# A change to a kernel

A Trainium2 kernel in Tile. Each change is traced through the code before it is run; then its result is given, and at the end why.

## The inputs

From the reference program:

~~~python
D_MODEL = 1024
BATCH = 1
SEQ = 256
DEPTH = 4
N_MIXERS = 3
PLE_DIM = 256
D_FF = 4 * D_MODEL
EPS = 1e-6
NEG_INF = -1e30
S5_GROUP = 16
S5_GROUPS = D_MODEL // S5_GROUP
S5_STATE = 64
S5_CHUNK = 128
FOX_HEADS = 16
FOX_HEAD_DIM = D_MODEL // FOX_HEADS
FOX_IN = 3 * D_MODEL + FOX_HEADS
Q_BLOCK = 128
GLA_HEADS = 4
GLA_KD = D_MODEL // 2
GLA_VD = D_MODEL
GLA_DK = GLA_KD // GLA_HEADS
GLA_DV = GLA_VD // GLA_HEADS
GLA_RANK = 16
GLA_GATE_NORM = 16.0
GLA_CHUNK = 64
GLA_IN = 2 * GLA_KD + 2 * GLA_VD + GLA_RANK
N_A = (DEPTH + 2) // 3
N_B = (DEPTH + 1) // 3
N_C = DEPTH // 3
kernel_name = "hybrid_s5_fox_gla_trunk"
_drawn_inputs = setup_inputs
def setup_inputs(seed: int = 0) -> dict:
    key = jax.random.key(seed)
    ks = iter(jax.random.split(key, 40))
    f32 = jnp.float32
    def nrm(shape, scale):
        return jax.random.normal(next(ks), shape, f32) * scale
    def gain(shape):
        return 1.0 + nrm(shape, 0.02)
    D = D_MODEL
    inputs = {}
    inputs['x'] = nrm((BATCH, SEQ, D), 1.0)
    inputs['p'] = nrm((DEPTH, BATCH, SEQ, PLE_DIM), 1.0)
    inputs['norm_mix'] = gain((DEPTH, D))
    inputs['norm_mlp'] = gain((DEPTH, D))
    inputs['norm_ple'] = gain((DEPTH, D))
    inputs['s5_w_in'] = nrm((N_A, D, D), D ** -0.5)
    inputs['s5_lam_re'] = -0.5 + nrm((N_A, S5_GROUPS, S5_STATE), 0.01)
    inputs['s5_lam_im'] = (math.pi * jnp.arange(S5_STATE, dtype=f32))[None, None, :] + nrm((N_A, S5_GROUPS, S5_STATE), 0.01)
    inputs['s5_log_dt'] = jax.random.uniform(next(ks), (N_A, S5_GROUPS), f32, minval=math.log(1e-3), maxval=math.log(1e-1))
    inputs['s5_b_re'] = nrm((N_A, S5_GROUPS, S5_STATE, S5_GROUP), (2 * S5_GROUP) ** -0.5)
    inputs['s5_b_im'] = nrm((N_A, S5_GROUPS, S5_STATE, S5_GROUP), (2 * S5_GROUP) ** -0.5)
    inputs['s5_c_re'] = nrm((N_A, S5_GROUPS, S5_GROUP, S5_STATE), (S5_STATE) ** -0.5)
    inputs['s5_c_im'] = nrm((N_A, S5_GROUPS, S5_GROUP, S5_STATE), (S5_STATE) ** -0.5)
    inputs['s5_d'] = nrm((N_A, D), 1.0)
    inputs['s5_w_glu'] = nrm((N_A, D, 2 * D), D ** -0.5)
    inputs['s5_w_out'] = nrm((N_A, D, D), D ** -0.5)
    inputs['fox_w_in'] = nrm((N_B, D, FOX_IN), D ** -0.5)
    inputs['fox_b_f'] = jax.random.uniform(next(ks), (N_B, FOX_HEADS), f32, minval=1.0, maxval=5.0)
    inputs['fox_w_out'] = nrm((N_B, D, D), D ** -0.5)
    inputs['gla_w_in'] = nrm((N_C, D, GLA_IN), D ** -0.5)
    inputs['gla_w_g2'] = nrm((N_C, GLA_RANK, GLA_KD), GLA_RANK ** -0.5)
    inputs['gla_b_g'] = nrm((N_C, GLA_KD), 0.1)
    inputs['gla_norm'] = gain((N_C, GLA_VD))
    inputs['gla_w_out'] = nrm((N_C, GLA_VD, D), GLA_VD ** -0.5)
    inputs['mlp_w1'] = nrm((DEPTH, D, D_FF), D ** -0.5)
    inputs['mlp_w2'] = nrm((DEPTH, D_FF, D), D_FF ** -0.5)
    inputs['ple_proj'] = nrm((DEPTH, PLE_DIM, D), PLE_DIM ** -0.5)
    inputs['ple_gate'] = nrm((DEPTH, D, D), D ** -0.5)
    inputs['final_norm'] = gain((D,))
    return inputs
def setup_inputs(seed=0):
    import zlib
    import numpy as np
    out = dict(_drawn_inputs(seed))
    spreads = {}
    factors = {'norm_mix': 3.358,
     'norm_ple': 8.0,
     's5_lam_re': 8.0,
     'gla_b_g': 4.121,
     'gla_norm': 8.0,
     'final_norm': 2.745}
    for name, (base, spread) in spreads.items():
        noise = np.random.default_rng([zlib.crc32(name.encode()), seed]).standard_normal(out[name].shape)
        drawn = base * np.exp(spread * noise) if base else spread * noise
        out[name] = __import__('jax').numpy.asarray(drawn.astype(out[name].dtype))
    for name, factor in factors.items():
        out[name] = (out[name] * factor).astype(out[name].dtype)
    return out
~~~

## The kernel

This version passes the check below. Parts that the changes do not touch are left out, as marked.

~~~python
import math
from contextlib import contextmanager, nullcontext
import concourse.bass as bass
import concourse.tile as tile
from concourse import mybir
from concourse.masks import make_identity
from concourse._compat import with_exitstack
F32 = mybir.dt.float32
F32R = mybir.dt.float32r
BF16 = mybir.dt.bfloat16
AF = mybir.ActivationFunctionType
ALU = mybir.AluOpType
AX = mybir.AxisListType
PSUM = bass.MemoryType.PSUM
T, D, FF, DEPTH = 256, 1024, 4096, 4
EPS = 1e-6
UK = 2
BUFS = {"raw": 3, "wh": 4, "wl": 4, "x4": 4, "m4": 6, "win": 1, "c4": 6, "qo": 2, "tm": 3, "s2": 10, "a2": 4, "wt": 4, "g2": 2, "bx": 1,
        "acc": 3, "wk": 3, "po": 1, "mk": 1}
FIRST = """i0 w2 w3 r0 x0 f2 w4 o0 j2 P0 s0 k0 w5 u1 w6 d0 e0 y0 r1 i1 f3 x1 t0 o1 j3 k1 g0 u2 w7 l0 P1 d1 s1 a0 p0 e1 y1 r2 i2 x2 t1 o2 k2 g1 u3 p1 p2 d2 p3 d3 l1 b0 l2 d4 a1
d5 s2 e2 y2 l3 b1 r3 i3 x3 t2 o3 k3 g2 l4 d6 a2 l5 d7 b2 s3 e3 y3 l6 l7 t3 g3 a3 b3"""
LATER = """D0 D2 D1 D3 c0 w0 w2 n0 z0 f0 q0 w1 z1 D4 D5 u0 w3 P0 u1 w4 D6 D7 d0 x0 s0 w5 d1 f1 q1 x1 e0 w6 y0 u2 s1 w7 t0 l0 g0 f2 x2 u3 P1 e1 q2 y1 l1 d2
s2 p0 p1 t1 g1 f3 x3 q3 p2 e2 y2 p3 d3 s3 a0 t2 g2 l2 d4 b0 l3 d5 a1 e3 l4 d6 b1 l5 d7 y3 a2 l6 t3 b2 l7 g3 a3 b3"""
MLP = "f0 f1 f2 s00 f3 s10 s20 s30 s01 s11 f4 s21 f5 s31 f6 s40 f7 s50 s60 s70 s41 s51 s61 s71"
def _turn():
    import numpy as np
    left, parts = 2.0 * math.pi, []
    for bits in (12, 12, 24):
        m, e = math.frexp(left)
        c = math.ldexp(round(m * 2 ** bits), e - bits)
        parts.append(float(np.float32(c)))
        left -= parts[-1]
    return parts
# ... lines 34 to 40 left out
class Trunk:
    def __init__(self, ctx, tc, A):
# ... lines 43 to 48 left out
        self.dram = pool("dram", bufs=1, space=bass.MemoryType.DRAM)
# ... lines 50 to 54 left out
        P = 128
        const = lambda name, shape, dt=F32: self.const.tile(shape, dt, name=name)
        self.lam = self.s5_load(0)
        self.gains = const("gains", [P, 3 * DEPTH + 1, 8])
        nc.sync.dma_start(self.gains, A["gains"])
        self.HH = [const(f"h{k}", [P, 2, T]) for k in range(4)]
        self.H = [self.HH[k // 2][:, k % 2] for k in range(8)]
        for k in range(4):
            if k == 2:
                self.raw0 = self.half(A["s5_w_in"][0], 0)
            nc.sync.dma_start(self.HH[k], A["xT"][k * 256:(k + 1) * 256, :].rearrange("(k p) t -> p k t", p=P))
        self.ident = const("ident", [P, P])
        make_identity(nc, self.ident)
        self.mhalf = const("mhalf", [P, 1])
        nc.gpsimd.memset(self.mhalf, -0.5)
        self.mean = const("mean", [P, 1])
        nc.gpsimd.memset(self.mean, 1.0 / D)
        self.ones = const("ones", [P, P])
        nc.gpsimd.memset(self.ones, 1.0)
        self.blk = const("blk", [P, 2])
        nc.gpsimd.affine_select(self.blk[:, 0:1], self.ones[:, :1], [[0, 1]], ALU.is_ge, 0.0, base=63, channel_multiplier=-1)
        nc.gpsimd.affine_select(self.blk[:, 1:2], self.ones[:, :1], [[0, 1]], ALU.is_ge, 0.0, base=-64, channel_multiplier=1)
        self.nblk = const("nblk", [P, 2])
        nc.scalar.mul(self.nblk, self.blk, -1.0)
        self.eye16 = const("eye16", [P, 16])
        eyes = const("eyes", [P, 64])
        nc.vector.tensor_tensor(eyes, self.ident[:, 0:64], self.ident[:, 64:128], ALU.add)
        nc.vector.tensor_tensor(eyes[:, 0:32], eyes[:, 0:32], eyes[:, 32:64], ALU.add)
        nc.vector.tensor_tensor(self.eye16, eyes[:, 0:16], eyes[:, 16:32], ALU.add)
        self.zero = const("zero", [1, 512], BF16)
        nc.gpsimd.memset(self.zero, 0.0)
        self.halfpi = const("halfpi", [P, 1])
        nc.gpsimd.memset(self.halfpi, math.pi / 2)
        self.tms = [const(f"tm{i}", [P, 8, 4, 16]) for i in range(3)]
# ... lines 89 to 91 left out
    def in_order(self, *engines):
        traced = self.nc.cur_bb.bb.instructions
        before = traced[-1]
        yield
        start = next(k for k in reversed(range(len(traced))) if traced[k] is before) + 1
        for e in engines:
            last = None
            for i in [i for i in traced[start:] if i.engine == e]:
                if last is not None:
                    self.tc.add_manual_dep(i, last.name, mybir.DependencyInfo(mybir.DependencyClass.NoSync, mybir.DependencyReason.DATA), reason="in_order")
                last = i
    def masks(self):
        nc, P = self.nc, 128
        const = lambda name, shape, dt=F32: self.const.tile(shape, dt, name=name)
        self.far = const("far", [P, T])
        self.tc.keep_in_program_order(nc.gpsimd.memset(self.far, 0.0))
        nc.gpsimd.affine_select(self.far, self.far, [[-1, T]], ALU.is_ge, 1e30, base=128, channel_multiplier=1)
        self.causal = const("causal", [P, 4, 64], mybir.dt.int8)
# ... lines 110 to 113 left out
    def t2(self, name, shape=(128, 512), dt=F32, tag="s2"):
        return self.sc.tile(list(shape), dt, name=name, tag=tag, bufs=BUFS[tag])
    def a2(self, name, shape=(128, 512), dt=F32):
        return self.t2(name, shape, dt, "a2")
    def g2(self, name, shape=(128, 512), dt=F32):
        return self.t2(name, shape, dt, "g2")
    def f2(self, name, shape=(128, 2, T), dt=F32):
        return self.t2(name, shape, dt, "s2")
    def t4(self, name, shape=(128, 1024), dt=F32, tag="m4"):
        return self.sc.tile(list(shape), dt, name=name, tag=tag, bufs=BUFS[tag])
    def small(self, name, shape, dt=F32, bufs=2):
        return self.sm.tile(list(shape), dt, name=name, bufs=bufs)
    def psum(self, shape=(128, 512), tag="wk"):
        return self.pp.tile(list(shape), F32, name=tag, tag=tag, bufs=BUFS[tag])
    def ktiles(self, name, n=8, tag="x4"):
        return [self.t4(name, (128, 2, 2, T), F32R, tag) for _ in range(n // 2)]
    def raw(self, src, nk, nc_):
        raw = self.wp.tile([128, nk, nc_], F32, name="raw", tag="raw", bufs=BUFS["raw"])
        with self.tc.issue_after(self.raw_after.ins) if self.raw_after else nullcontext():
            self.last_unit = self.nc.sync.dma_start(raw, src.rearrange("(k p) n -> p k n", p=128))
        return raw
    def parts(self, raw, scale=None):
        nc = self.nc
        hi, lo = (self.wp.tile(list(raw.shape), F32R, name=n, tag=t, bufs=BUFS[t]) for n, t in (("whi", "wh"), ("wlo", "wl")))
        if scale is None:
            nc.scalar.copy(hi, raw)
            with self.tc.issue_after(self.lo_after[0].ins) if self.lo_after else nullcontext():
                self.last_lo = nc.vector.tensor_tensor(lo, raw, hi.bitcast(F32), ALU.subtract)
        else:
            nc.scalar.mul(hi, raw, scale)
            nc.vector.scalar_tensor_tensor(lo, raw, scale, hi.bitcast(F32), ALU.mult, ALU.subtract)
        return hi, lo
    def unit(self, src, nk, nc_, scale=None):
        return self.parts(self.raw(src, nk, nc_), scale)
    def units(self, w, nk, cb, scale=None):
        for k in range(0, nk, UK):
            yield k, self.unit(w[k * 128:(k + UK) * 128, cb * 512:(cb + 1) * 512], UK, 512, scale)
    def col(self, ps, x, hi, lo, first, last):
        mm = self.nc.tensor.matmul
        mm(ps, hi, x[:, 0], start=first, stop=False, skip_group_check=True)
        mm(ps, hi, x[:, 1], start=False, stop=False, skip_group_check=True)
        self.last_mm = mm(ps, lo, x[:, 0], start=False, stop=last, skip_group_check=True)
    def dense(self, x, w, evac, cbs=(0, 1), scale=None, mid=None, tags=("acc", "acc")):
        nk = 2 * len(x)
        i = 0
        for cb in cbs:
            ps = [self.psum((128, 2, T), tags[cb % 2]) for _ in range(2)]
            for k0, (hi, lo) in self.units(w, nk, cb, scale):
# ... lines 162 to 167 left out
    def pairs(self, ps, x, hi, lo, k, first, last):
        for n in range(4):
            s = slice(n * 128, (n + 1) * 128)
# ... lines 171 to 173 left out
    def wide(self, ps, x, hi, lo, k, first, last):
        mm = self.nc.tensor.matmul
        for n in range(4):
            s = slice(n * 128, (n + 1) * 128)
            v = [x[(k + i) // 2][:, (k + i) % 2] for i in range(UK)]
            for i in range(UK):
                mm(ps[n], hi[:, i, s], v[i], start=first and i == 0, stop=False, skip_group_check=True)
            for i in range(UK):
                self.last_mm = mm(ps[n][:, 0], lo[:, i, s], v[i][:, 0], start=False, stop=last and i == UK - 1, skip_group_check=True)
    def banks(self, tags):
        return [self.psum((128, 2, T), t) for t in tags]
    def summed(self, dst, ps):
        for i, p in enumerate(ps):
            self.nc.scalar.copy(dst[:, i], p[:, 1])
            self.nc.vector.tensor_tensor(dst[:, i], p[:, 0], dst[:, i], ALU.add)
        return dst
    def rows(self, x, w, cb, evac):
        mm = self.nc.tensor.matmul
        nk = 2 * len(x)
        ps = [self.psum(tag="acc") for _ in range(2)]
        for k0, (hi, lo) in self.units(w, nk, cb):
            for half in range(2):
                t = slice(half * 128, (half + 1) * 128)
# ... lines 197 to 213 left out
        ps = self.psum((128, 4, 128), tag)
# ... lines 215 to 236 left out
    def squares(self):
        nc = self.nc
        acc = None
        for k in range(4):
# ... lines 241 to 244 left out
            else:
                acc = sq
# ... lines 247 to 250 left out
        ps = self.psum((128, 2))
# ... lines 252 to 255 left out
    def inverse_root(self, ps, power=-0.5):
# ... lines 257 to 266 left out
        ps = self.psum((128, T))
# ... lines 268 to 379 left out
        ps = self.psum((16, T))
# ... lines 381 to 384 left out
    def fox(self, l):
        nc, A = self.nc, self.A
        NH, HD = 16, 64
# ... lines 388 to 399 left out
        cf = self.a2("cf", (NH, 2, T))
# ... lines 401 to 441 left out
        for cb in range(2):
# ... lines 443 to 445 left out
            for quad in range(2):
                hs = list(range(quad * 4, quad * 4 + 4))
                parts = [(0, hs), (1, hs[:2]), (1, hs[2:])]
# ... lines 449 to 451 left out
                po = self.psum((128, 2, T), "po")
# ... lines 453 to 457 left out
    def gla(self, l):
        nc, A = self.nc, self.A
        NH, DK, DV = 4, 128, 256
# ... lines 461 to 486 left out
        nc.scalar.activation(kd, last, AF.Exp, scale=1.0 / 16.0)
# ... lines 488 to 516 left out
        state = [self.a2("state", (128, 2, DV)) for b in range(2)]
        os = [[None, None], [None, None]]
        att = []
        for half in range(2):
# ... lines 521 to 529 left out
            att.append(at)
        for half in range(2):
            at = att[half]
            for b in range(2):
                po = self.psum((128, 2, DV))
                for c in range(2):
                    cs = slice(c * 64, (c + 1) * 64)
                    ts = slice(half * 128 + c * 64, half * 128 + (c + 1) * 64)
                    first = half == 0 and c == 0
                    final = half == 1 and c == 1
                    for hh in range(2):
                        h = 2 * b + hh
                        nc.tensor.matmul(po[cs, hh, :], at[cs, h, :], v[half][b][cs, hh * DV:(hh + 1) * DV], start=True, stop=first)
                        if not first:
                            nc.tensor.matmul(po[cs, hh, :], e1[:, h, ts], state[b][:, hh, :], start=False, stop=True)
                    if final:
                        continue
                    pu = self.psum((128, 2, DV))
# ... lines 548 to 551 left out
                    if first:
                        nc.vector.tensor_copy(state[b], pu)
                    else:
                        for hh in range(2):
                            nc.vector.scalar_tensor_tensor(state[b][:, hh, :], state[b][:, hh, :], kd[:, 2 * b + hh, 2 * half + c],
                                                           pu[:, hh, :], ALU.mult, ALU.add)
                ss = self.small("oss", [128, 2])
                for hh in range(2):
                    junk = self.sc.tile([128, DV], BF16, name="junk", tag="junk", bufs=1)
                    nc.scalar.activation(junk, po[:, hh, :], AF.Square, accum_out=ss[:, hh:hh + 1])
                nc.gpsimd.tensor_scalar(ss, ss, 1.0 / DV, EPS, ALU.mult, ALU.add)
                nc.gpsimd.tensor_tensor(ss, ss, self.mhalf.broadcast_to([128, 2]), ALU.pow)
                o = self.t2("o", (128, 2, DV))
                for hh in range(2):
                    nc.vector.scalar_tensor_tensor(o[:, hh, :], po[:, hh, :], ss[:, hh:hh + 1], gn[:, b, hh * DV:(hh + 1) * DV], ALU.mult, ALU.mult)
                os[half][b] = o.rearrange("p h d -> p (h d)")
        oT = self.ktiles("o")
        for b in range(2):
            def gate(half, ps):
                nc.scalar.activation(sr[:, half], ps, AF.Silu, scale=rows[:, half:half + 1])
            sr = self.t4("silu", (128, 2, 512), tag="c4")
# ... lines 573 to 577 left out
    def two(self, dst, a, b, c, d, op, tmp):
        V = self.nc.vector
        V.tensor_tensor(dst, a, b, ALU.mult)
        V.tensor_tensor(tmp, c, d, ALU.mult)
        V.tensor_tensor(dst, dst, tmp, op)
# ... lines 583 to 586 left out
    def s5_scalars(self, j, late=False):
        nc = self.nc
        V = nc.vector
        lam = self.lam if self.lam is not None else self.s5_load(j)
# ... lines 591 to 593 left out
        (nc.sync if late else nc.gpsimd).dma_start(sd, self.A["s5_dT"][j])
        new = lambda name: self.small(name, [128, 32], bufs=1)
        tt = V.tensor_tensor
# ... lines 597 to 605 left out
        V.tensor_scalar(k, th, 1.0 / (2.0 * math.pi), magic, ALU.mult, ALU.add)
        V.tensor_scalar(k, k, magic, None, ALU.subtract)
        for c in TURN:
            V.tensor_scalar(t, k, c, None, ALU.mult)
            tt(th, th, t, ALU.subtract)
        sh, ch, sn, cs = new("sh"), new("ch"), new("sn"), new("cs")
        yield
        nc.scalar.activation(sh, th, AF.Sin, scale=0.5)
        V.tensor_scalar(t, th, -1.0, None, ALU.mult)
        yield
        tt(t, t, th, ALU.min)
        nc.scalar.activation(ch, t, AF.Sin, scale=0.5, bias=self.halfpi)
        yield
        tt(sn, sh, ch, ALU.mult)
        V.tensor_scalar(sn, sn, 2.0, None, ALU.mult)
        tt(cs, sh, sh, ALU.mult)
        V.tensor_scalar(cs, cs, -2.0, 1.0, ALU.mult, ALU.add)
# ... lines 623 to 626 left out
        def cmul(dst, x, y, *shape):
            dims = "abc"[:len(shape)]
            tmp = [prod[:, i, :math.prod(shape)].rearrange(f"x ({' '.join(dims)}) -> x {' '.join(dims)}", **dict(zip(dims[1:], shape[1:]))) for i in range(2)]
            self.two(dst[0], x[0], y[0], x[1], y[1], ALU.subtract, tmp[0])
            self.two(dst[1], x[0], y[1], x[1], y[0], ALU.add, tmp[1])
# ... lines 632 to 637 left out
        yield
        if not late:
            self.tab = self.s5_table(j, F)
# ... lines 641 to 643 left out
        tt(den, den, t, ALU.add)
        nc.vector.reciprocal(den, den)
        V.tensor_scalar(nr, are, -1.0, None, ALU.add)
        G = self.small("cpow", [128, 4, 2, 5, 8], bufs=1)
        blocks = lambda x: x.rearrange("x (b p) -> x b p", b=4)
        g = lambda m: (G[:, :, 0, m, :], G[:, :, 1, m, :])
        gs = lambda a, b: tuple(G[:, :, i, a:b, :].rearrange("x b m p -> x m b p") for i in range(2))
        self.two(cre, nr, lr, aim, li, ALU.add, t)
        tt(g(0)[0], blocks(cre), blocks(den), ALU.mult)
        self.two(cim, aim, lr, nr, li, ALU.subtract, t)
        tt(g(0)[1], blocks(cim), blocks(den), ALU.mult)
        yield
        a1, a2 = (tuple(blocks(x) for x in power(m)) for m in (1, 2))
        cmul(g(1), g(0), a1, 4, 8)
        yield
        cmul(gs(2, 4), gs(0, 2), tuple(x.unsqueeze(1).broadcast_to([128, 2, 4, 8]) for x in a2), 2, 4, 8)
        cmul(g(4), g(2), a2, 4, 8)
        yield
        F1, by_pair = self.small("F1", [128, 2, 32, 8], bufs=1), self.small("F8", [128, 32, 2, 8], bufs=1)
        F8 = by_pair.rearrange("x p i k -> x i p k")
        ri = lambda f: (f[:, 0], f[:, 1]) if f is F1 else (f[:, 1], f[:, 0])
        c2, s2 = new("c2"), new("s2x")
        V.tensor_scalar(t, sn, -2.0, None, ALU.mult)
        tt(c2, t, sn, ALU.mult)
        V.tensor_scalar(c2, c2, 1.0, None, ALU.add)
        tt(s2, t, cs, ALU.mult)
        V.tensor_scalar(s2, s2, -1.0, None, ALU.mult)
        V.tensor_scalar(t, s2, -2.0, None, ALU.mult)
        tt(t, t, s2, ALU.mult)
        V.tensor_scalar(F1[:, 0, :, 0], t, 1.0, None, ALU.add)
        V.tensor_scalar(t, s2, 2.0, None, ALU.mult)
        tt(F1[:, 1, :, 0], t, c2, ALU.mult)
        at = lambda f, a, b: tuple(x[:, :, a:b] for x in ri(f))
        rep = lambda f, a, n: tuple(x[:, :, a:a + 1].broadcast_to([128, 32, n]) for x in ri(f))
        for m in (1, 2, 4):
            yield
# ... lines 680 to 682 left out
        for x, y in zip(ri(F8), ri(F1)):
            V.tensor_copy(x[:, :, 1], y[:, :, 7])
        yield
        cmul(at(F8, 2, 3), at(F8, 1, 2), at(F8, 1, 2), 32, 1)
        cmul(at(F8, 3, 5), at(F8, 1, 3), rep(F8, 2, 2), 32, 2)
        yield
        cmul(at(F8, 5, 8), at(F8, 1, 4), rep(F8, 4, 3), 32, 3)
        d = self.small("dd", [128, 8, 16], bufs=1)
        self.tc.keep_in_program_order(V.tensor_tensor(d, self.eye16.unsqueeze(1).broadcast_to([128, 8, 16]), sd.unsqueeze(2).broadcast_to([128, 8, 16]), ALU.mult))
        r4 = new("r4")
        tt(r4, mag, mag, ALU.mult)
        tt(r4, r4, r4, ALU.mult)
        q = dict(cpow=G, powers=F, r4=r4, F1=F1, F8=by_pair, d=d)
        return q
    def s5_table(self, j, F):
        nc = self.nc
        ps = self.psum((128, 2, 128), "mk")
        nc.tensor.matmul(ps.rearrange("p i x -> p (i x)"), self.zero[:, 0:128], self.zero[:, 0:256], start=True, stop=True)
        for i in range(2):
            nc.tensor.transpose(ps[:, i, :], F[:, i].rearrange("x s p -> x (s p)"), self.ident)
# ... lines 703 to 712 stand in the diff
        for i in range(2):
# ... lines 714 to 721 stand in the diff
        nc, v = self.nc, self.ident.rearrange("x (s p) -> x p s", p=32)[:, b * 8:(b + 1) * 8]
        nc.scalar.copy(self.pick.rearrange("x p (c s) -> x p c s", s=4), v.unsqueeze(2).broadcast_to([128, 8, 16, 4]))
# ... lines 724 to 735 stand in the diff
        return bc
    def s5_in(self, b, bT, cf, ahead=False):
# ... lines 738 to 756 stand in the diff
        ps = slice(b * 8, b * 8 + 8)
        rot = self.t4("rot", (128, 8, 2, 64), tag="c4" if ahead else "m4")
        other = self.scratch((8, 2, 64))
        F1 = [q["F1"][:, i, ps, :].unsqueeze(2).broadcast_to([128, 8, 16, 8]) for i in range(2)]
        F8 = q["F8"][:, ps].rearrange("x p i a -> x p (i a)").unsqueeze(3).broadcast_to([128, 8, 16, 8])
        for t, f in zip((rot, other), F1):
            nc.vector.tensor_tensor(t.rearrange("x p i (a b) -> x p (i a) b", b=8), f, F8, ALU.mult)
        yield
        nc.vector.tensor_tensor(rot[:, :, 0], rot[:, :, 0], other[:, :, 1], ALU.add)
        nc.vector.tensor_tensor(rot[:, :, 1], rot[:, :, 1], other[:, :, 0], ALU.subtract)
        return self.keep(b, 1, rot, ahead)
    def scratch(self, shape):
        return self.sc.tile([128, *shape], F32, name="scratch", tag="win", bufs=BUFS["win"])
    def s5_way_out(self, q, b, bc, ahead=False):
        nc = self.nc
        ps = slice(b * 8, b * 8 + 8)
        Q = self.sc.tile([128, 2, 5, 8, 16], F32, name="qo", tag="qo", bufs=BUFS["qo"])
        other = self.scratch((2, 5, 8, 16))
        pw = q["cpow"][:, b].rearrange("x i m p -> x (i m) p").unsqueeze(3).broadcast_to([128, 10, 8, 16])
        for i, t in enumerate((Q, other)):
            nc.vector.tensor_tensor(t.rearrange("x i m p c -> x (i m) p c"), bc[:, 2 + i].unsqueeze(1).broadcast_to([128, 10, 8, 16]), pw, ALU.mult)
        yield
        f, g = (t.rearrange("x i m p c -> x i (m p c)") for t in (Q, other))
        nc.vector.tensor_tensor(f[:, 0], f[:, 0], g[:, 1], ALU.subtract)
        nc.vector.tensor_tensor(f[:, 1], f[:, 1], g[:, 0], ALU.add)
        qo = [Q[:, i] for i in range(2)]
        out = [self.keep(b, 2, qo[i][:, 1:5], ahead, i * 512) for i in range(2)]
# ... lines 784 to 791 stand in the diff
        nc = self.nc
        pk = self.psum((128, 2, 4, 16), "mk")
        rows = [slice(32 * r, 32 * r + 32) for r in range(4)]
        for h in range(2):
            for i in range(2):
                for r in range(4):
                    p = 2 * r + h
                    nc.tensor.matmul(pk[rows[r], h], bx[:, i, p].rearrange("x g c -> x (g c)"), qo[i][:, 0:4, p, :],
                                     start=h == i == 0, stop=False, skip_group_check=True)
        for r in range(4):
            nc.tensor.matmul(pk[rows[r], :, 0, :], self.ident[rows[r], rows[r]], dd[rows[r]], start=False, stop=True, skip_group_check=True)
        kk = self.t2("kk", (128, 2, 64))
        nc.scalar.copy(kk, pk.rearrange("x h l c -> x h (l c)"))
        if not ahead and b == 0:
            self.lags = self.dram.tile([4, 32, 512], F32, name="lags")
# ... lines 807 to 811 left out
    def s5_lags(self, b, kk, queues):
        tm = self.tms[b % len(self.tms)]
        v = tm.rearrange("(x s) p i c -> x s p (i c)", s=4)
# ... lines 815 to 818 left out
        return tm
    def flat(self, t):
        dims = " ".join("abcde"[:len(t.shape) - 1])
        return t.rearrange(f"x {dims} -> x ({dims})")
    def flat2(self, t):
        return t.rearrange("x i p n -> x i (p n)")
    def keep(self, b, i, t, ahead, at=0):
        if ahead:
            f = self.flat(t)
            self.nc.gpsimd.dma_start(self.kept[0][b, i, 0:f.shape[0], at:at + f.shape[1]], f)
        return t
    def s5_inputs(self, u):
        U = self.t2("U", (128, 8, 64))
        for p in range(8):
            queue = self.nc.scalar if p % 2 else self.nc.sync
# ... lines 834 to 857 stand in the diff
        return R, P, W
    def s5_turned(self, R, P, W, rot, split):
        V = self.nc.vector
        s, c = rot[:, :, 0], rot[:, :, 1]
        V.memset(P[:, :, :, 0:1], 0.0)
        r, c, s = R[:, :, :, 0:63], c[:, :, 0:63], s[:, :, 0:63]
        V.tensor_tensor(P[:, :, :, 1:64], r, c.unsqueeze(1).broadcast_to([128, 2, 8, 63]), ALU.mult)
        if split:
            V.memset(W[:, :, :, 0:1], 0.0)
            V.tensor_tensor(W[:, 0, :, 1:64], r[:, 1], s, ALU.mult)
            V.scalar_tensor_tensor(W[:, 1, :, 1:64], r[:, 0], -1.0, s, ALU.mult, ALU.mult)
            return [[P[:, i], W[:, i]] for i in range(2)]
        w = W[:, :, :, 1:64]
        V.tensor_tensor(w, r, s.unsqueeze(1).broadcast_to([128, 2, 8, 63]), ALU.mult)
        V.tensor_tensor(P[:, 0, :, 1:64], P[:, 0, :, 1:64], w[:, 1], ALU.add)
        V.tensor_tensor(P[:, 1, :, 1:64], P[:, 1, :, 1:64], w[:, 0], ALU.subtract)
# ... lines 874 to 892 stand in the diff
        for i in range(4):
            self.nc.tensor.transpose(pg[:, :, i::4], G[:, i].rearrange("x p c -> x (p c)"), self.ident)
        self.nc.scalar.copy(hi, pg)
        return pg
    def s5_ahead(self, l):
        j = l // 3
        q = yield from self.s5_scalars(j, late=True)
        self.kept = self.dram.tile([4, 4, 128, 1024], F32, name="kept"), q["r4"]
        yield
        yield
        tab = self.s5_table(j, q["powers"])
        made = self.s5_fetch_in(j, 0), self.s5_fetch_powers(tab, 0), self.s5_fetch_out(j, 0)
        yield
        parts = None
        for b in range(4):
            bT, cf, bc = made
            yield
            yield from self.s5_rot(q, b, ahead=True)
            yield
            if parts:
                self.s5_inside(b - 1, *parts, ahead=True)
            yield from self.s5_in(b, bT, cf, ahead=True)
            yield
            parts = yield from self.s5_way_out(q, b, bc, ahead=True)
            if b < 3:
                made = self.s5_fetch_in(j, b + 1), self.s5_fetch_powers(tab, b + 1), self.s5_fetch_out(j, b + 1)
        yield
        yield
        self.s5_inside(3, *parts, ahead=True)
    def s5(self, l):
# ... lines 923 to 929 left out
        for b, sg in enumerate(self.sg):
# ... lines 931 to 934 left out
            self.dense(gT, A["s5_w_glu"][l // 3], left, (b,), tags=("acc", "wk"))
        self.lo_after, self.raw_after = [], None
        self.out_proj(m, A["s5_w_out"][l // 3])
    def s5_start(self, l):
        nc, A = self.nc, self.A
        j = l // 3
        first = self.kept is None
        w_in, w_glu = A["s5_w_in"][j], A["s5_w_glu"][j]
        v = {}
        us, parts, rots, ins, outs, xs, states, Gs, units, bcs, bTs = ({} for _ in range(11))
        gT = []
        q = {}
        def fetch(b, i, shape, tag):
            t = self.t4("kept", shape, tag=tag)
            f = self.flat(t)
            self.tc.keep_in_program_order(nc.gpsimd.dma_start(f, self.kept[0][b, i, :, :f.shape[1]]))
            return t
        def decay(b):
            d0 = self.t2("decay", (128, 8, 64))
            nc.scalar.copy(d0, (q["r4"] if first else self.kept[1])[:, b * 8:(b + 1) * 8].unsqueeze(2).broadcast_to([128, 8, 64]))
# ... lines 955 to 958 left out
        def w(i, between=None):
            with self.tc.issue_after(v["mm"].ins) if "mm" in v else nullcontext():
                product(i, between)
        def product(i, between):
            b, i = i // 2, i % 2
            if i == 0:
                us[b] = self.psum((128, 2, T), "acc")
            ps = us[b]
            raw = units.pop(("h", 2 * b + i))
            for n in range(2):
                c = slice(n * 128, (n + 1) * 128)
                for k in range(4):
                    self.last_mm = nc.tensor.matmul(ps[:, n], raw[:, k, c], x[4 * i + k], start=i == k == n == 0, stop=i == 1 and k == 3, skip_group_check=True)
                if n == 0 and between:
                    between()
        def u(b):
            t = self.t2("u", (128, 2, 4, 64))
            last = nc.vector.tensor_tensor(t.rearrange("x k s j -> x k j s"), us[b].rearrange("x k (j s) -> x k j s", s=4),
                                           v["r"].rearrange("x (j s) -> x j s", s=4).unsqueeze(1).broadcast_to([128, 2, 64, 4]), ALU.mult)
            us[b] = self.s5_inputs(t.rearrange("x k s j -> x k (s j)"))
            return last
        def c(_):
            for k in range(8):
                nc.scalar.activation(x[k], self.H[k], AF.Identity, scale=self.gains[:, l, k:k + 1])
            v["sq"] = self.squares()
        def n(_):
            v["ms"] = self.mean_squares(v["sq"])
        def z(i):
            if i == 0:
                v["rows"] = self.inverse_root(v["ms"])
            else:
                v["r"] = self.rstd(v["rows"])
        def f(b):
# ... lines 992 to 998 stand in the diff
                rots[b] = fetch(b, 1, (128, 8, 2, 64), "m4"), decay(b)
        def j_(b):
            bcs[b] = self.s5_fetch_out(j, b, self.tc.keep_in_program_order)
        def q_(b):
            t = fetch(b, 2, (128, 2, 4, 8, 16), "m4")
            outs[b] = [t[:, i] for i in range(2)], self.s5_lags(b, self.kept[0][b, 3, 0:32, 0:512].rearrange("x (p f) -> x p f", p=8), (nc.gpsimd,))
        def r(b):
            rots[b] = drain(self.s5_rot(q, b) if b else rot), decay(b)
        def i(b):
            ins[b] = drain(self.s5_in(b, *parts[b]))
        def o(b):
            outs[b] = drain(self.s5_way_out(q, b, bcs[b]))
        def k(b):
            outs[b] = self.s5_inside(b, *outs[b])
        def x_(b):
            xs[b] = self.s5_way_in(us[b], ins[b])
        def s(b):
            states[b] = self.s5_states(xs[b], *rots[b])
        def e(b):
            states[b] = self.s5_turned(*states[b], rots[b][0], first)
        def y(b):
            Gs[b] = self.s5_outputs(us[b], states[b], *outs[b])
        def t(b):
            gT.extend([] if gT else self.ktiles("g"))
            Gs[b] = self.s5_turn_over(Gs[b], gT[b][:, :, 0])
        def g(b):
            hi, lo = gT[b][:, :, 0], gT[b][:, :, 1]
            v["last"] = nc.vector.tensor_tensor(lo, Gs[b], hi.bitcast(F32), ALU.subtract)
        def P(cb):
# ... lines 1028 to 1032 left out
            v["praws"].append(self.raw(A["ple_proj"][l][:, cb * 512:(cb + 1) * 512], UK, 512))
        def p(_):
# ... lines 1035 to 1037 left out
        def ahead(i):
            with nullcontext() if first else self.tc.issue_after(self.last_gelu.ins):
                units[i % 2, i // 2] = self.parts(units[i % 2, i // 2])
        def gate(cb, b):
            if b == 0:
                v[cb] = self.banks(("acc", "wk") if cb else ("acc", "acc"))
            self.pairs(v[cb], gT, *units.pop((cb, b)), 2 * b, b == 0, b == 3)
            if b == 3:
                sg = [self.f2("sg") for _ in range(2)]
                for d, ps in zip(sg, v[cb]):
                    nc.scalar.activation(d, ps, AF.Sigmoid)
                self.sg.append(sg)
        steps = dict(D=D, w=w, u=u, c=c, n=n, z=z, f=f, j=j_, q=q_, r=r, i=i, o=o, k=k, x=x_, s=s, e=e, y=y, t=t, g=g, P=P, p=p, d=d, l=ahead, a=lambda b: gate(0, b),
# ... lines 1051 to 1056 left out
        x = [self.t4("x", (128, 4, T), tag="x4") for _ in range(2)]
        x = [x[k // 4][:, k % 4] for k in range(8)]
        if first:
# ... lines 1060 to 1062 left out
            scalars, v["ms"] = self.s5_scalars(j), self.psum((128, 2))
            def scaled(k):
                for i in range(2 * k, 2 * k + 2):
                    nc.scalar.activation(x[i], self.H[i], AF.Identity, scale=self.gains[:, l, i:i + 1])
# ... lines 1067 to 1069 left out
            def mean(k, sq):
                for i in range(2):
                    for half in range(2):
                        nc.tensor.matmul(v["ms"][:, half:half + 1], sq[:, i, half * 128:(half + 1) * 128], self.mean, start=k == i == half == 0,
                                         stop=k == 3 and i == 1, skip_group_check=True)
            with self.in_order(mybir.EngineType.Activation, mybir.EngineType.PE):
                warm = self.psum((128, 128), "po")
                def busy(n):
                    for _ in range(n):
# ... lines 1079 to 1089 left out
                def between():
# ... lines 1091 to 1093 left out
                    sq.append(scaled(3))
# ... lines 1095 to 1102 left out
                with self.in_order(mybir.EngineType.DVE):
                    z(1)
                    rot = self.s5_rot(q, 0)
                    next(rot)
                    f(0)
                    v["mm"] = self.last_mm
                    v["u"] = u(0)
            run("f1 j1")
        def rest():
            with self.tc.issue_after(v["u"].ins) if first else nullcontext():
                return run(FIRST if first else LATER)
        return rest
    def final(self, out):
        nc = self.nc
        gain = self.t4("gain", (128, 8, 128))
        for k in range(8):
            nc.gpsimd.tensor_scalar(gain[:, k], self.ident, self.gains[:, 3 * DEPTH, k:k + 1], None, ALU.mult)
        ms = self.psum((128, 2))
        hT = [[self.psum((128, 4, 128), tag) for tag in tags] for tags in (("acc", "acc"), ("po", "mk"))]
        sq = [self.t4("sq", (128, 4, T), tag="c4") for _ in range(2)]
        halves = [slice(half * 128, (half + 1) * 128) for half in range(2)]
        def turn(k):
            for half, t in enumerate(halves):
                nc.tensor.matmul(hT[k // 4][half][:, k % 4], self.H[k][:, t], gain[:, k], start=True, stop=True)
        def mean(x, first, last):
            for half, t in enumerate(halves):
                self.last_mm = nc.tensor.matmul(ms[:, half:half + 1], x[:, t], self.mean, start=first and half == 0, stop=last, skip_group_check=True)
        for k in range(4):
            nc.scalar.activation(sq[0][:, k], self.H[k], AF.Square)
        nc.vector.tensor_tensor(sq[0][:, 0:2], sq[0][:, 0:2], sq[0][:, 2:4], ALU.add)
        with self.tc.issue_after(self.last_mm.ins):
# ... lines 1134 to 1139 left out
        for k in range(4, 8, 2):
            with self.tc.issue_after(self.last_mm.ins):
                for i in range(2):
                    mean(sq[1][:, k + i - 4], False, k + i == 7)
            with self.tc.issue_after(self.last_mm.ins):
# ... lines 1145 to 1147 left out
        for half in range(2):
            o = self.t4("fin", (128, 2, 512))
            for c in range(2):
# ... lines 1151 to 1153 left out
                else:
                    nc.scalar.activation(v, ps, AF.Identity, scale=r[:, half:half + 1])
            nc.sync.dma_start(out[half * 128:(half + 1) * 128, :], o.rearrange("t c f -> t (c f)"))
@with_exitstack
def trunk_kernel(ctx, tc, A, out, plan=None):
    t = Trunk(ctx, tc, A)
    if plan is None:
        plan = [(k, l) for l in range(DEPTH) for k in (("s5", "fox", "gla")[l % 3], "mlp", "ple")]
    for i, (kind, l) in enumerate(plan):
        if kind == "s5" and t.ahead is not None:
            for _ in t.ahead:
# ... lines 1165 to 1171 left out
def layout(inputs):
    import numpy as np
    a = {k: np.asarray(v) for k, v in inputs.items()}
    o = {k: a[k] for k in ("mlp_w1", "mlp_w2", "ple_proj", "ple_gate", "s5_w_in", "s5_w_out")}
    o["xT"] = a["x"][0].T
    gains = np.concatenate([a["norm_mix"], a["norm_mlp"], a["norm_ple"], a["final_norm"][None]])
    o["gains"] = gains.reshape(3 * DEPTH + 1, 8, 128).transpose(2, 0, 1)
    o["pT"] = a["p"][:, 0].transpose(0, 2, 1)
    for k in ("fox_w_in", "fox_w_out", "gla_w_in", "gla_w_g2", "gla_norm", "gla_w_out"):
        o[k] = a[k][0]
    o["fox_bf"] = a["fox_b_f"][0][:, None]
    o["gla_bg"] = a["gla_b_g"][0].reshape(4, 128).T
    side = lambda w: w.reshape(8, 128, 16).transpose(1, 0, 2)
    o["fox_wf"] = side(o["fox_w_in"][:, 3072:])
# ... lines 1186 to 1196 stand in the diff
    o["s5_bc"] = np.stack([b(a["s5_b_re"]), b(a["s5_b_im"]), c(a["s5_c_re"]), c(a["s5_c_im"])], axis=3)
    return {k: np.ascontiguousarray(v) for k, v in o.items()}
def kernel(**inputs):
    import concourse.bacc as bacc
    from concourse.bass_utils import run_bass_kernel_spmd
    nc = bacc.Bacc("TRN2", target_bir_lowering=False, num_devices=1)
    arrays = layout(inputs)
    A = {k: nc.dram_tensor(k, v.shape, mybir.dt.from_np(v.dtype), kind="ExternalInput").ap() for k, v in arrays.items()}
    out = nc.dram_tensor("out", (T, D), F32, kind="ExternalOutput").ap()
    with tile.TileContext(nc, schedule_with_timeline_sim=True) as tc:
        trunk_kernel(tc, A, out)
    r = run_bass_kernel_spmd(nc, [arrays], core_ids=[0])
    return r.results[0]["out"].reshape(1, T, D)
~~~

## The check

Each version is built for the chip and then run in the instruction-level simulator with its race detector on. The run must end, and the outputs must be finite and agree with the reference within bounds. A version can fail by a data race, a semaphore race, a deadlock, NaN or inf, wrong values, a read of memory that it has not written, or a refusal by the build. The simulator fills memory that was never written with NaN and refuses most reads of bytes that still belong to an earlier tile. Tile gives a tile its slot at its first write; tiles of one tag take their slots in the order in which the code first writes them, while other ready work may be reordered; a deadlock over slots is found when the kernel is built.

## Change 1, to the kernel above

~~~diff
--- before.py
+++ after.py
@@ -703,10 +703,10 @@
         ct = self.a2("ct", (128, 2, 2, 64))
         nc.scalar.copy(ct.rearrange("x i g n -> x i (g n)"), ps)
         self.ct = ct
-        tab = self.dram.tile([2, 4, 4, 2, 8, 64], F32, name=f"tab{j}")
+        tab = self.dram.tile([2, 4, 4, 2, 2, 4, 64], F32, name=f"tab{j}")
         for i in range(2):
             for g in range(2):
-                nc.gpsimd.dma_start(tab[g, :, :, i].rearrange("s b p n -> (s b) p n"), ct[:, i, g, :])
+                nc.gpsimd.dma_start(tab[g, :, :, :, i].rearrange("s b h p n -> (s b h) p n"), ct[:, i, g, :])
         return tab
     def s5_spread(self, b):
         out = []
@@ -714,8 +714,8 @@
             ps = self.psum()
             for p in range(8):
                 for g in range(2):
-                    self.last_mm = self.nc.tensor.matmul(ps[g * 64:(g + 1) * 64, p * 64:(p + 1) * 64], self.pick[:, p], self.ct[:, i, g, :], start=True, stop=True, skip_group_check=True)
-            out.append(ps)
+                    self.last_mm = self.nc.tensor.matmul(ps[g * 64:(g + 1) * 64, p * 64:(p + 1) * 64], self.pick[:, p], self.ct[:, i, g ^ (p > 3), :], start=True, stop=True, skip_group_check=True)
+            out.append(ps.rearrange("x (h k) -> x h k", h=2))
         return out
     def s5_pick(self, b):
         self.pick = self.t2("pick", (128, 8, 64))
@@ -724,12 +724,14 @@
     def s5_fetch_in(self, j, b, pin=lambda x: x):
         bT = self.t4("bT", (128, 2, 512), tag="wt")
         pin(self.nc.gpsimd.dma_start(bT, self.A["s5_bT"][j, b]))
-        return bT
+        return bT.rearrange("x i (h k) -> x i h k", h=2)
     def s5_fetch_powers(self, tab, b, pin=lambda x: x):
-        cf = self.t4("coef", (128, 2, 512), tag="wt")
+        cf = self.t4("coef", (128, 2, 2, 256), tag="wt")
         for g in range(2):
-            pin(self.nc.gpsimd.dma_start(cf[g * 64:(g + 1) * 64], tab[g, :, b].rearrange("s i p n -> s (i p n)").unsqueeze(0).broadcast_to([16, 4, 1024])))
-        return cf
+            for h in range(2):
+                pin(self.nc.gpsimd.dma_start(cf[g * 64:(g + 1) * 64, h].rearrange("x i k -> x (i k)"),
+                                             tab[g ^ h, :, b, h].rearrange("s i p n -> s (i p n)").unsqueeze(0).broadcast_to([16, 4, 512])))
+        return [cf[:, :, i] for i in range(2)]
     def s5_fetch_out(self, j, b, pin=lambda x: x):
         bc = self.g2("bc", (128, 4, 8, 16))
         pin(self.nc.gpsimd.dma_start(bc, self.A["s5_bc"][j, :, b]))
@@ -738,19 +740,19 @@
         nc = self.nc
         if not ahead:
             w = [self.wp.tile([128, 2, 8, 64], F32, name=n, tag=n, bufs=BUFS[n]) for n in ("wh", "wl")]
-            f = [t.rearrange("x i p n -> x i (p n)") for t in w]
+            f = [t.rearrange("x i (h p) n -> x i h (p n)", h=2) for t in w]
             re, im = cf
-            nc.vector.tensor_tensor(f[0], bT, re.unsqueeze(1).broadcast_to([128, 2, 512]), ALU.mult)
+            nc.vector.tensor_tensor(f[0], bT, re.unsqueeze(1).broadcast_to([128, 2, 2, 256]), ALU.mult)
             nc.vector.tensor_tensor(f[1][:, 0], bT[:, 0], im, ALU.mult)
             nc.vector.scalar_tensor_tensor(f[1][:, 1], bT[:, 1], -1.0, im, ALU.mult, ALU.mult)
             return [[w[0][:, 0], w[1][:, 1]], [w[1][:, 0], w[0][:, 1]]]
         win = self.t4("win", (128, 2, 8, 64), tag="c4")
-        w = [self.flat(win[:, i]) for i in range(2)]
-        t = self.scratch((2, 512))
+        w = [win[:, i].rearrange("x (h p) n -> x h (p n)", h=2) for i in range(2)]
+        t = self.scratch((2, 2, 256))
         t = [t[:, i] for i in range(2)]
-        self.two(w[0], bT[:, 0], cf[:, 0], bT[:, 1], cf[:, 1], ALU.subtract, t[0])
-        yield
-        self.two(w[1], bT[:, 0], cf[:, 1], bT[:, 1], cf[:, 0], ALU.add, t[1])
+        self.two(w[0], bT[:, 0], cf[0], bT[:, 1], cf[1], ALU.subtract, t[0])
+        yield
+        self.two(w[1], bT[:, 0], cf[1], bT[:, 1], cf[0], ALU.add, t[1])
         self.keep(b, 0, win, ahead)
     def s5_rot(self, q, b, ahead=False):
         nc = self.nc
@@ -784,8 +786,9 @@
         yield
         bx = self.t2("bx", (128, 2, 8, 2, 16), tag="bx")
         for g in range(2):
-            nc.scalar.activation(bx[:, 0, :, g, :], bc[:, 0], AF.Identity, scale=self.blk[:, g:g + 1])
-            nc.scalar.activation(bx[:, 1, :, g, :], bc[:, 1], AF.Identity, scale=self.nblk[:, g:g + 1])
+            for i, m in enumerate((self.blk, self.nblk)):
+                for h in range(2):
+                    nc.scalar.activation(bx[:, i, 4 * h:4 * h + 4, g ^ h, :], bc[:, i, 4 * h:4 * h + 4], AF.Identity, scale=m[:, g:g + 1])
         dd = q["d"][:, 2 * b:2 * b + 2]
         return out, qo, bx, dd
     def s5_inside(self, b, out, qo, bx, dd, ahead=False):
@@ -834,24 +837,25 @@
             queue.dma_start(U[:, p], u[p % 4 * 32:p % 4 * 32 + 32, p // 4].rearrange("x (s j) -> x s j", s=4))
         return U
     def s5_way_in(self, U, win):
-        xs = []
+        xs = [self.psum((128, 2, 4, 64)) for _ in range(2)]
+        gs = [slice(g * 64, (g + 1) * 64) for g in range(2)]
         for ri in range(2):
-            px = self.psum((128, 8, 64))
-            for p in range(8):
+            for p in range(4):
                 for i, w in enumerate(win[ri]):
-                    for g in range(2):
-                        r = slice(g * 64, (g + 1) * 64)
-                        self.nc.tensor.matmul(px[r, p, :], w[r, p], U[r, p, :], start=i == 0, stop=i == len(win[ri]) - 1, skip_group_check=True)
-            xs.append(px)
+                    for h in range(2):
+                        for g in range(2):
+                            self.nc.tensor.matmul(xs[h][gs[g ^ h], ri, p], w[gs[g], 4 * h + p], U[gs[g], 4 * h + p], start=i == 0,
+                                                  stop=i == len(win[ri]) - 1, skip_group_check=True)
         return xs
     def s5_states(self, xs, rot, d0):
         V = self.nc.vector
         R, P, W = (self.t4(n, (128, 2, 8, 64), tag="c4") for n in ("R", "P", "W"))
-        X, Y = (t.rearrange("x i p j -> x (i p j)").rearrange("x (p i j) -> x p i j", p=8, i=2) for t in (P, W))
-        for t, px in zip((X, Y), xs):
-            V.tensor_tensor(t, px.unsqueeze(2).broadcast_to([128, 8, 2, 64]), rot, ALU.mult)
-        V.tensor_tensor(R[:, 0], X[:, :, 1], Y[:, :, 0], ALU.add)
-        V.tensor_tensor(R[:, 1], X[:, :, 0], Y[:, :, 1], ALU.subtract)
+        for h, (t, px) in enumerate(zip((P, W), xs)):
+            p = slice(4 * h, 4 * h + 4)
+            t = self.flat(t).rearrange("x (r p i j) -> x r p i j", r=2, p=4, i=2)
+            V.tensor_tensor(t, px.unsqueeze(3).broadcast_to([128, 2, 4, 2, 64]), rot[:, p].unsqueeze(1).broadcast_to([128, 2, 4, 2, 64]), ALU.mult)
+            V.tensor_tensor(R[:, 0, p], t[:, 0, :, 1], t[:, 1, :, 0], ALU.add)
+            V.tensor_tensor(R[:, 1, p], t[:, 0, :, 0], t[:, 1, :, 1], ALU.subtract)
         flat = lambda t: t.rearrange("x p j -> x (p j)")
         for i in range(2):
             V.tensor_tensor_scan(flat(R[:, i]), flat(d0), flat(R[:, i]), 0.0, ALU.mult, ALU.add)
@@ -874,19 +878,24 @@
         return [[P[:, 0]], [P[:, 1]]]
     def s5_outputs(self, U, terms, out, tm):
         nc = self.nc
-        py = self.psum((128, 8, 64), "mk")
+        py = [self.psum((128, 4, 64), tag) for tag in ("mk", "po")]
         gs = [slice(g * 64, (g + 1) * 64) for g in range(2)]
-        def add(x, w, start=False, stop=False):
-            for p in range(8):
+        parts = [(t[n], out[i]) for n in range(len(terms[0])) for i, t in enumerate(terms)]
+        def add(n, p):
+            for h in range(2) if n else (p // 4,):
                 for g in range(2):
-                    nc.tensor.matmul(py[gs[g], p, :], x[gs[g], p, :], w[gs[g], :, p] if w is not tm else w[gs[g], p], start=start and p == 0,
-                                     stop=stop and p == 7, skip_group_check=True)
-        add(U, tm, start=True)
-        parts = [(t[n], out[i]) for n in range(len(terms[0])) for i, t in enumerate(terms)]
-        for n, (t, w) in enumerate(parts):
-            add(t, w, stop=n == len(parts) - 1)
+                    q = 4 * h + p % 4
+                    x, w = (U, tm[gs[g], q]) if n == 0 else (parts[n - 1][0], parts[n - 1][1][gs[g ^ h], :, q])
+                    r = gs[g] if n == 0 else gs[g ^ h]
+                    nc.tensor.matmul(py[h][gs[g], p % 4, :], x[r, q, :], w, start=n == p % 4 == 0, stop=n == len(parts) and p == 3, skip_group_check=True)
+        for p in range(8):
+            add(0, p)
+        for n in range(1, len(parts) + 1):
+            for p in range(4):
+                add(n, p)
         G = self.t2("G", (128, 4, 8, 16))
-        self.last_gelu = nc.scalar.activation(G, py.rearrange("x p (i c) -> x i p c", i=4), AF.Gelu_apprx_tanh)
+        for h in range(2):
+            self.last_gelu = nc.scalar.activation(G[:, :, 4 * h:4 * h + 4], py[h].rearrange("x p (i c) -> x i p c", i=4), AF.Gelu_apprx_tanh)
         return G
     def s5_turn_over(self, G, hi):
         pg = self.psum((128, 2, T), "po")
@@ -992,7 +1001,7 @@
             if first:
                 bT = bTs[b] if b in bTs else self.s5_fetch_in(j, b, self.tc.keep_in_program_order)
                 cf = self.s5_fetch_powers(self.tab, b, self.tc.keep_in_program_order) if b else None
-                parts[b] = bT, [cf[:, i] for i in range(2)] if b else self.s5_spread(b)
+                parts[b] = bT, cf if b else self.s5_spread(b)
             else:
                 win = fetch(b, 0, (128, 2, 8, 64), "win")
                 ins[b] = [[win[:, i]] for i in range(2)]
@@ -1186,11 +1195,15 @@
     o["gla_wg"] = side(o["gla_w_in"][:, 3072:])
     n = a["s5_lam_re"].shape[0]
     o["s5_w_glu"] = a["s5_w_glu"].reshape(n, 4, 8, 2, 16, 2 * D).transpose(0, 1, 3, 2, 4, 5).reshape(n, D, 2 * D)
-    state = lambda v: v.reshape(n, 32, 2, 64).transpose(0, 2, 3, 1).reshape(n, 128, 32)
+    def turned(v, g, p):
+        v = np.moveaxis(v, (g, p), (0, 1))
+        v = np.stack([np.where((np.arange(v.shape[1]) % 8 > 3).reshape(-1, *[1] * (v.ndim - 2)), v[1 - i], v[i]) for i in range(2)])
+        return np.moveaxis(v, (0, 1), (g, p))
+    state = lambda v: turned(v.reshape(n, 32, 2, 64), 2, 1).transpose(0, 2, 3, 1).reshape(n, 128, 32)
     ldt = np.broadcast_to(a["s5_log_dt"][:, :, None], a["s5_lam_re"].shape)
     o["s5_lam"] = np.stack([state(a["s5_lam_re"]), state(a["s5_lam_im"]), state(ldt)], axis=2)
-    b = lambda v: v.reshape(n, 4, 8, 2, 64, 16).transpose(0, 3, 4, 1, 2, 5).reshape(n, 128, 4, 8, 16)
-    c = lambda v: v.reshape(n, 4, 8, 2, 16, 64).transpose(0, 3, 5, 1, 2, 4).reshape(n, 128, 4, 8, 16)
+    b = lambda v: turned(v.reshape(n, 4, 8, 2, 64, 16), 3, 2).transpose(0, 3, 4, 1, 2, 5).reshape(n, 128, 4, 8, 16)
+    c = lambda v: turned(v.reshape(n, 4, 8, 2, 16, 64), 3, 2).transpose(0, 3, 5, 1, 2, 4).reshape(n, 128, 4, 8, 16)
     o["s5_dT"] = a["s5_d"].reshape(n, 4, 4, 2, 32).transpose(0, 2, 4, 1, 3).reshape(n, 128, 8)
     bT = lambda v: np.broadcast_to(v.reshape(n, 4, 8, 2, 64, 16).transpose(0, 1, 3, 5, 2, 4)[:, :, :, :, None], (n, 4, 2, 16, 4, 8, 64)).reshape(n, 4, 128, 512)
     o["s5_bT"] = np.stack([bT(a["s5_b_re"]), bT(a["s5_b_im"])], axis=3)
~~~

### Trace

1. The hunks.
- `s5_table`: DRAM `tab` becomes [g, s, b, h, i, p4, n], the same bytes.
- `s5_spread`: reads `ct[:, i, g ^ (p > 3)]` and returns (h k) views of "wk" PSUM tiles.
- `s5_fetch_in`, `s5_fetch_powers`: `bT` is viewed (i h k). `cf` is [128, h, i, 256], tag "wt", with four gpsimd DMAs in place of two.
- `s5_in`: views with h.
- `s5_way_out`: `bx` is written by eight activations at slot `g ^ h`.
- `s5_way_in`: two "wk" tiles, one per h, [128, ri, 4, 64], output on `gs[g ^ h]`.
- `s5_states`: loops over h, with `P` and `W` as scratch.
- `s5_outputs`: two PSUM tiles, "mk" and "po", and two Gelus.
- `f`: passes the list `cf`.
- `layout`: `turned` swaps the partition halves for pairs with p%8 > 3, in lam, b and c. `s5_bT`, `s5_dT` and `s5_w_glu` are not turned.

2. The convention. For pairs 4..7 of a block, state half g holds group g^1. In `state` the pair axis has 32 entries, and `% 8 > 3` picks 4..7, 12..15 and so on. In `b` and `c` the p axis has 8 entries. `v[1 - i]` has ndim−1 dimensions and so does the mask. Everything derived from lam (`F`, `cpow`, `F1`, `F8`, `r4`, hence `rot` and `decay`) follows it. The input side (`U`, `bT`, `tm`, `G`) keeps true groups.

3. `s5_table`. `ct` partitions are (s, pair32) = (s b h p), 4·4·2·4 = 128. The destination `tab[g,:,:,:,i]` is [s,b,h,p,n], rearranged to (s b h) = 32, p = 4, n = 64. Can (s b h) merge? In elements the strides are h 512, b 1024, s 4096, each the next size times the next stride, so it merges. All four (i, g) are written, covering `tab`. The index g of `ct` is the state half.

4. `s5_fetch_powers`. Input half g, which is true group g, needs powers at state half g^h, and the source is `tab[g ^ h, :, b, h]`. (i p n) has strides 256, 64, 1 and merges to 512. The source has 16·4·512 elements; the destination has 64 partitions × 512 contiguous. The partition order (c, s) is as before. The four DMAs cover g × h with disjoint bytes, and Tile orders them after the table writes. `cf[:, :, i]` is [128, h, 256], which matches `bT[:, i]`. `s5_spread` for b = 0: p = 3 gives g, p = 4 gives `g ^ True` = g^1, and columns p·64 split as h = p//4. Both paths agree.

5. `s5_in`. `f[0]` is [128, i, h, 256] and `re.unsqueeze(1)` broadcasts to the same shape, three free dims. For b = 0 one input is PSUM, the other SBUF, which is legal. In the ahead path `w[i]`, `t[i]` and `cf[i]` are all [128, 2, 256]; the scratch stays 4 KiB. `win` keeps the (i, p, n) order that `fetch` reads.

6. `s5_way_in`, flags. Each tile is 2·4·64·4 = 2048 B, one bank. On the first layer `len(win[ri])` is 2. At ri=0, p=0, i=0: (h0,g0) starts `xs[0]` rows 0:64, (h0,g1) rows 64:128, (h1,g0) `xs[1]` rows 64:128, (h1,g1) rows 0:64. The Trainium skill, page "PSUM — Partial Sum Buffer", states that a start clears the bits of the whole bank on the quadrants written. Each bank half gets one start, and then i=1 accumulates on the same columns before p=1 starts there again. At ri=1, p=3 earlier columns lose bits only, and they are finished. Group g of pair 4+p lands on half g^1, as step 2 requires.

7. Row tiles in one bank. Do two row tiles write one bank × quadrant? In `s5_way_in`, rows `gs[a]` of `xs[h]` are always written from operand rows `gs[a ^ h]`, a single row tile. In `s5_outputs`, `py[0]` half g is always written from rows `gs[g]`. `py[1]` half g is written from rows `gs[g]` at n=0 and from `gs[g ^ 1]` at n ≥ 1, so two row tiles meet there. Issue sequence: `add(0,7)` writes `py[1]` half 0 from rows 0:64, then half 1 from rows 64:128. `add(1,0)` writes `py[0]` twice, then `py[1]` half 0 from rows 64:128, then half 1 from rows 0:64. The same PSUM page warns that different row tiles writing one bank × quadrant together collide, and Tile gives two TensorE instructions queue order only.

8. Can those writes overlap? The Trainium skill, page "TensorE: Matmul & The Clock Gate", says matmuls start and end in program order, and those on distinct row groups run concurrently. The last n=0 write to `py[1]` half 0 uses rows 0:64. Between it and the write from rows 64:128 stand `add(0,7)` g=1 and the two `py[0]` matmuls, of which g=0 reuses array tile (0,0) with new weights. For half 1, the `py[0]` g=1 matmul reuses tile (64,64) in between. An LDWEIGHTS overlaps only on differing row groups or through the background buffer, and the full-tile matmul that follows on the same cells streams after the earlier one. So each switch of row tile has a matmul on the earlier tile in between. This holds in code order; whether the scheduler and detector keep to it is not printed, and it remains a possible fault.

9. `s5_outputs`, flags and values. `start=n == p % 4 == 0` is true at p=0 (`py[0]`) and p=4 (`py[1]`), once per half. p=1..3 and 5..7 overwrite on clear bits, and n ≥ 1 accumulates on set bits. `q = 4*h + p % 4` runs 0..7. At n ≥ 1 both `x` and `w` take rows `gs[g ^ h]`, so they share a start partition, and the state of true group g goes to output half g. `G[:, :, 4h:4h+4]` is fully written by the two Gelus.

10. The "po" slot (`bufs` 1). Order in FIRST: y0, t0, y1, t1 … y3, t3; LATER alternates the same way. `py[1]` of y0 is released by its Gelu, which needs only y0. `pg` of t0 follows and is held until g0, which needs only `hi` and precedes y1. In FIRST `warm` belongs to the opening. `gate` uses "acc" and "wk". The bodies of `P`, `p` and `d` are left out. "wk" still takes two tiles per `s5_way_in`, both freed in `s5_states`. No cycle appears in the printed lines.

11. `s5_states`. `t` is (r p i j) = 2·4·2·64 = 1024, the whole of `P` or `W`, and one input is PSUM. Old formula: R0 = X·rot1 + Y·rot0, R1 = X·rot0 − Y·rot1. New: `t[:,0,:,1] + t[:,1,:,0]` and `t[:,0,:,0] - t[:,1,:,1]`, the same terms. h=0 and 1 cover p 0..7 before the scan.

12. `bx`. State half g goes to slot g^h, its true group, so `pk` rows (g c) stay in true order for `dd` and `tm`. All (i, h, slot) are written once. Here h is p//4 while `s5_inside` uses p = 2r+h on absolute p, which is unaffected.

13. Weighing. Layouts, flags and coverage close. No fault is certain. The riskiest access is the write to `py[1]` from `gs[g ^ h]` after the n=0 writes, separated by `for h in range(2)` issuing `py[0]` first. A bank-conflict report is the possible failure; a pass is forecast.

Verdict before the run: it passes the check (chance of passing: 62 in 100).

### Result

The version failed with a data race.

~~~text
PsumBankConflict: PSUM bank conflict (core 0): PE WRITE(po_646) and the earlier PE WRITE(po_646) both use PSUM bank 3, partitions 0-31, and nothing orders them: the earlier instruction is PE instruction #235 and engine PE is only synchronized with PE instructions through #199. PSUM collision: two Tensor Engine matmuls from different row tiles (stationary operands at SBUF partitions 0 and 64, tiling mode 64x64) write the same PSUM bank quadrant (partitions 0-63 and 0-63) without ordering. The PE array runs different row tiles of one tiling mode concurrently; on trn2 this is NRT error 1004 (PSUM_COLLISION) at 4 or more fp32 columns per matmul and silently wrong sums at 1-2 columns.
Prior Instruction I-661 :  PE Matmult out=[dt.float32@po_646_set+192:[[256, 64], [1, 64]]] in=[dt.float32@tm0_111_set+448:[[512, 64], [1, 64]], dt.float32@U_421_set+448:[[512, 64], [1, 64]]] start_tensor_calc=False stop_tensor_calc=False tile_size=(64, 64) tile_position=(0, 0) 
Current Instruction I-665 :  PE Matmult out=[dt.float32@po_646_set:[[256, 64], [1, 64]]] in=[dt.float32@qo_546_set+82112:[[1280, 64], [128, 4], [1, 16]], dt.float32@P_568_set+65792:[[1024, 64], [1, 64]]] start_tensor_calc=False stop_tensor_calc=False tile_size=(64, 64) tile_position=(64, 0) 
~~~

## Trying a fix

Step 7 found this meeting; step 8's separation is not ordering. I-661 is `add(0,7)`, g=0, from partition 0; I-665 is `add(1,0)`, h=1, g=0, from partition 64, both on po_646's lower half. A semaphore round trip through VectorE must separate the two phases.

~~~diff
--- before.py
+++ after.py
@@ -888,13 +888,18 @@
                     x, w = (U, tm[gs[g], q]) if n == 0 else (parts[n - 1][0], parts[n - 1][1][gs[g ^ h], :, q])
                     r = gs[g] if n == 0 else gs[g ^ h]
-                    nc.tensor.matmul(py[h][gs[g], p % 4, :], x[r, q, :], w, start=n == p % 4 == 0, stop=n == len(parts) and p == 3, skip_group_check=True)
+                    nc.tensor.matmul(py[h][gs[g], p % 4, :], x[r, q, :], w, start=p % 4 == 0 and n in (0, h),
+                                     stop=p == 7 or n == len(parts) and p == 3, skip_group_check=True)
         for p in range(8):
             add(0, p)
+        G = self.t2("G", (128, 4, 8, 16))
+        ys = [t.rearrange("x p (i c) -> x i p c", i=4) for t in py]
+        late = G[:, :, 4:8]
+        nc.vector.tensor_copy(late, ys[1])
         for n in range(1, len(parts) + 1):
             for p in range(4):
                 add(n, p)
-        G = self.t2("G", (128, 4, 8, 16))
-        for h in range(2):
-            self.last_gelu = nc.scalar.activation(G[:, :, 4 * h:4 * h + 4], py[h].rearrange("x p (i c) -> x i p c", i=4), AF.Gelu_apprx_tanh)
+        nc.vector.tensor_tensor(late, ys[1], late, ALU.add)
+        for h, y in enumerate((ys[0], late)):
+            self.last_gelu = nc.scalar.activation(G[:, :, 4 * h:4 * h + 4], y, AF.Gelu_apprx_tanh)
         return G
     def s5_turn_over(self, G, hi):
~~~

The copy waits for all n=0 writes of `py[1]`, and its n=1 writes wait for the copy, so the row tiles cannot meet. A new start makes n=1 overwrite; the saved term is added before Gelu. No tile is added, and `G` keeps its place in the order of tag "s2". Its earlier first write brings a small slot risk; a hidden fault in the left-out lines weighs more. Chance of passing: 80 in 100.

The patched version passed the check.

The run confirms that the wait on VectorE's copy orders the two phases of `py[1]`; the patched version was not run on a chip. It cures the fault: n=1 starts afresh only after the copy has read the n=0 sum. It adds a copy and an add, and the n=1 writes to `py[1]` wait for the copy. "Through VectorE must separate" is too strong: a ScalarE read, or one row tile per quadrant, would serve too.

## Why change 1 failed

The rule is in the Trainium skill, page "PSUM — Partial Sum Buffer": matmuls from different row tiles of one tiling mode that write one bank × quadrant need synchronisation by software. Before the change `py[gs[g]]` was always fed from rows `gs[g]`, so each quadrant had one row tile.

The page measured error 1004 for overlapping writes of 4 or more columns, and these have 64. Whether they overlap across the three matmuls between them is not run. The page's AWS quote forbids sharing the whole bank, wider than the message's quadrant; the repair still shares banks, which a simulator pass does not settle for the chip.

The trace in hindsight. Step 7 found the exact pair. Step 8 weighed against it "So each switch of row tile has a matmul on the earlier tile in between". That sentence is true of the issue order; the error was to take such a matmul as separation, as if an intervening matmul on tile (0,0) made the earlier write complete. The TensorE page gives program order of starts and ends only, and says one matmul's drain overlaps the next one's fill. The PSUM page leaves synchronisation between row tiles to software, and `add` contained none.

Step 8's doubt about the scheduler was beside the point, since the message names the pair in code order. Its doubt about the detector was right. The pair stood on every call of `s5_outputs`, so step 13 should have ranked it as the expected failure, not as a possible one.

The trace named no second fault, and the run showed none.

To carry over. When a change moves the operands or the output of a matmul to other partitions or banks, list for each PSUM bank × quadrant the start partition of the operands of every matmul that writes it. Two different row tiles of one tiling mode that write it with only queue order between them are a conflict, whatever matmuls are issued in between.
